# A change to a kernel

A Trainium2 kernel in raw Bass. Each change is traced through the code before it is run; then its result is given, and at the end why.

## The inputs

From the reference program:

~~~python
D_MODEL = 1024
BATCH = 1
SEQ = 256
DEPTH = 2
HEAD_DIM = 64
ROPE_DIM = HEAD_DIM // 4
ROPE_THETA = 500000.0
Q_BLOCK = 128
FOX_HEADS = D_MODEL // (2 * HEAD_DIM)
NSA_HEADS = D_MODEL // (2 * HEAD_DIM)
NSA_KV_GROUPS = 2
NSA_HPG = NSA_HEADS // NSA_KV_GROUPS
CMP_BLOCK = 32
CMP_STRIDE = 16
CMP_HIDDEN = 2 * HEAD_DIM
SLC_BLOCK = 64
SLC_TOPK = 16
WINDOW = 512
DIFF_HEADS = D_MODEL // (2 * HEAD_DIM)
MEM_TOKENS = 256
MEM_HEADS = 4
D_FF = 256 * math.ceil(8 * D_MODEL / 3 / 256)
N_EVEN = (DEPTH + 1) // 2
N_ODD = DEPTH // 2
RMS_EPS = 1e-6
FOX_W = FOX_HEADS * HEAD_DIM
NSA_W = NSA_HEADS * HEAD_DIM
NSA_KV_W = NSA_KV_GROUPS * HEAD_DIM
EVEN_SPLITS = (FOX_W, FOX_W, FOX_W, FOX_HEADS, NSA_W) + (NSA_KV_W,) * 6 + (3 * NSA_HEADS,)
EVEN_IN = sum(EVEN_SPLITS)
MIX_W = FOX_W + NSA_W
DIFF_QK_W = DIFF_HEADS * 2 * HEAD_DIM
DIFF_V_W = DIFF_HEADS * 2 * HEAD_DIM
ODD_IN = 2 * DIFF_QK_W + DIFF_V_W
MEM_W = MEM_HEADS * HEAD_DIM
GRID_W = 64
EPS = 1e-6
NA_HEADS = 8
def setup_inputs(seed=0):
    out = dict(first_inputs(seed))
    for name, value in second_inputs(seed + 1).items():
        if name != "x":
            out[name + "_2"] = value
    return out
def setup_inputs(seed=0):
    import zlib
    import numpy as np
    out = dict(_drawn_inputs(seed))
    spreads = {}
    factors = {'ev_cmp_pos_k': 8.0,
     'ev_cmp_pos_v': 3.152,
     'od_subln_g': 4.622,
     'ffn1_norm_2': 4.678,
     'na_q_norm_2': 8.0,
     'na_k_norm_2': 8.0,
     'na_rpb_2': 26.411,
     'gla_gf_bias_2': 55.808,
     'gla_gb_bias_2': 57.512,
     'gla_out_norm_2': 7.679,
     'mla_cq_norm_2': 8.0,
     'mla_ckv_norm_2': 6.295,
     'mla_q_norm_2': 8.0,
     'mla_k_norm_2': 8.0,
     'ffn2_norm_2': 4.799,
     'gla_gf_up_2': 8.0,
     'gla_gb_up_2': 8.0}
    for name, (base, spread) in spreads.items():
        noise = np.random.default_rng([zlib.crc32(name.encode()), seed]).standard_normal(out[name].shape)
        drawn = base * np.exp(spread * noise) if base else spread * noise
        out[name] = __import__('jax').numpy.asarray(drawn.astype(out[name].dtype))
    for name, factor in factors.items():
        out[name] = (out[name] * factor).astype(out[name].dtype)
    return out
~~~

## The kernel

This version passes the check below. Parts that the changes do not touch are left out, as marked.

~~~python
import itertools
import math
from collections import namedtuple
from contextlib import ExitStack
import numpy as np
import concourse.bass as bass
from concourse import mybir
F32 = mybir.dt.float32
F32R = mybir.dt.float32r
BF16 = mybir.dt.bfloat16
I32 = mybir.dt.int32
ALU = mybir.AluOpType
ACT = mybir.ActivationFunctionType
AX = mybir.AxisListType
P = 128
T = 256
TT = T // P
D = 1024
KD = D // P
HD = 64
# ... lines 21 to 28 left out
NC = (T - CMP_BLOCK) // CMP_STRIDE + 1
D_FF = 2816
MEM_H = 4
# ... lines 32 to 34 left out
EV, at = {}, 0
# ... lines 36 to 39 left out
EV_IN = at
# ... lines 41 to 48 left out
MLA_H, MLA_NOPE, MLA_ROPE, MLA_V = 4, 128, 64, 128
# ... lines 50 to 53 left out
ZC, at = {}, 0
# ... lines 55 to 64 left out
def chunked(width):
    return tuple((c, min(512, width - c)) for c in range(0, width, 512))
TBL_LO = (NA_WIN_R - T // GRID_W) * RPB_C + NA_WIN_C - 1 - (GRID_W - 1)
TBL_HI = (NA_WIN_R - 2 + T // GRID_W) * RPB_C + NA_WIN_C - 1 + GRID_W
TBL_W = TBL_HI - TBL_LO
SLOT = 2048
RAW_SLOTS = 6
HI_SLOTS = 3
# ... lines 73 to 94 left out
    same = (p[:, None] // GLA_CHUNK) == (p[None, :] // GLA_CHUNK)
# ... lines 96 to 100 left out
    half = MLA_ROPE // 2
# ... lines 102 to 115 left out
        arrays.append(np.concatenate(cols, axis=1))
    return (*arrays, where)
def small_arrays(inputs):
    tiles, at_, row_of = [[], []], [0, 0], {}
# ... lines 120 to 152 left out
    def up(self, k=1):
        self.n += k
        return self.sem, k
    def now(self):
        return self.sem, self.n
# ... lines 158 to 163 left out
        self.held = False
        self.drained = start
# ... lines 166 to 171 left out
class Ready:
    def __init__(self, groups, n):
        self.groups, self.n = groups, n
    def upto(self, k):
        return self.groups[min((k - 1) // self.n, len(self.groups) - 1)]
class ByTile:
    def __init__(self, there, later):
# ... lines 179 to 193 stand in the diff
    nk = W.shape[0] // P
    for c, n in chunks:
        kk = nk
        while kk * n > SLOT:
            kk //= 2
        for k0 in range(0, nk, kk):
# ... lines 200 to 202 left out
def memory_units(wk, wv):
    units = []
    for k0 in range(0, KD, KD // 2):
        src = [w[k0 * P:(k0 + KD // 2) * P, :].rearrange("(k p) n -> p k n", p=P) for w in (wk, wv)]
# ... lines 207 to 211 left out
def ffn_units(wg, wu, wd):
    units = []
# ... lines 214 to 225 left out
def weight_stream(a):
    units = []
    for l in range(DEPTH):
        if l % 2 == 0:
            units += gemm_units(a["ev_w_in"][0], FOX_CHUNKS + NSA_CHUNKS)
            later = memory_units(a["ca_wk"][1], a["ca_wv"][1])
            units += memory_units(a["ca_wk"][0], a["ca_wv"][0]) + later[0:1]
            for m in "kv":
                w1 = a[f"ev_cmp_w1_{m}"][0].rearrange("(k p) n -> p k n", p=P)
                units.append(Unit((CMP_BLOCK // 2, P), lambda v, w1=w1: [(v, w1)], split=False))
            units += later[1:2]
            units += half_units(a["ev_w_out"][0], 0) + half_units(a["ev_w_out"][0], KD // 2)
# ... lines 238 to 245 stand in the diff
        gates = [gemm_units(w_in, [(ZC["gates"] + i * D + c, n) for c, n in chunked(D)]) for i in range(3)]
        units += ffn_units(a["ffn1_w1_2"][l], a["ffn1_w3_2"][l], a["ffn1_w2_2"][l])
        units += gemm_units(w_in, IN_CHUNKS)
        units += gates[0] + gemm_units(a["w_br_na_2"][l], chunked(D))
        half = len(gates[1]) // 2
# ... lines 251 to 256 left out
def program(nc, a, const_where, col_of, out):
    ctx = ExitStack()
    with ctx:
        place = {"next": -(-nc.sbuf_base // 32) * 32}
        def sb(name, shape, dt=F32, over=None):
# ... lines 262 to 273 left out
        h_hi = sb("h_hi", [P, KD, T], F32R)
        h_lo = sb("h_lo", [P, KD, T], F32R)
        hT2 = sb("hT2", [P, KD, T])
# ... lines 277 to 285 left out
        gate = sb("gate", [P, TT, D])
        qT = sb("qT", [P, KD, T])
        kT = sb("kT", [P, KD, T])
        cq_hi = sb("cq_hi", [P, 2, T], F32R, over=("z", 768))
# ... lines 290 to 295 stand in the diff
        w_hi = sb("w_hi", [P, HI_SLOTS, SLOT], F32R)
        gain = sb("gain", [P, TT, D])
        oT_hi = sb("oT_hi", [P, KD // 2, T], F32R, over=("o_buf", D))
        oT_lo = sb("oT_lo", [P, KD // 2, T], F32R)
        probs = sb("probs", [P, 2, 2, TT * T], over=("tmp", 0))
# ... lines 301 to 303 left out
        rs = sb("rs", [P, 32])
        jobstat = sb("jobstat", [P, 2, 16])
        rope = sb("rope", [P, 6, TT, ROPE_HALF])
        small = sb("small", [P, 128])
        up = sb("up", [GLA_RANK + 1, 2, T])
# ... lines 309 to 320 left out
        pe_did = signal("pe_did")
        act_did = signal("act_did")
        dve_did = signal("dve_did")
# ... lines 324 to 326 left out
        late_landed = signal("late_landed")
        gain_landed = [signal(f"gain_landed{i}") for i in range(4)]
        slot_landed = [signal(f"slot_landed{i}") for i in range(RAW_SLOTS)]
        out_landed = signal("out_landed")
# ... lines 331 to 339 stand in the diff
            v = (early if name in ("upto", "shift") else const)[0:rows_, c:c + w]
            return v if shape is None else v.rearrange("p (a b) -> p a b", a=shape[0])
        ident = C("ident")
        def marks():
            return Marks(pe_did.now(), act_did.now(), dve_did.now(), pool_did.now())
        def next_bank():
            b = min((b for b in banks if not b.held), key=lambda b: b.released)
            assert b.released < math.inf
            b.released = math.inf
            return b
# ... lines 350 to 359 left out
        def load(i):
            u = units[i]
            n = u.shape[0] * u.shape[1]
            slot = i % RAW_SLOTS
# ... lines 364 to 366 left out
            def _(sp):
                if i >= RAW_SLOTS:
                    sp.wait_ge(*units[i - RAW_SLOTS].used)
                for dst, src in u.parts(u.raw):
                    sp.dma_start(dst, src).then_inc(*slot_landed[slot].up(16))
            u.landed = slot_landed[slot].now()
            u.asked = turn["steps"]
# ... lines 374 to 380 stand in the diff
                @block.vector
                def _(dve):
                    dve.wait_ge(*rounded)
                    dve.tensor_tensor(lo_[:, cs], raw_[:, cs], hi[:, cs].bitcast(F32), ALU.subtract).then_inc(
                        *dve_did.up())
                u.parted = dve_did.now()
            behind = None
            for p0 in range(0, n, n // pieces):
                cs = slice(p0, p0 + n // pieces)
# ... lines 390 to 397 stand in the diff
                behind = cs, act_did.now()
                if pieces > 1:
                    yield True
            low(*behind)
            u.whole = True
            if pieces == 1:
                yield True
        def load_first(n):
# ... lines 406 to 427 stand in the diff
            for steps in (turn["under way"], prepare_steps(pieces)):
                for _ in steps:
                    pass
        def trickle(n=1):
            for _ in range(n):
                if next(turn["under way"], None) is None:
                    turn["under way"] = prepare_steps(PIECES)
                    next(turn["under way"], None)
        def take(ahead=True, pieces=1):
# ... lines 437 to 449 left out
        def to_T(nblk, src, dst, width=P, scale=None, group=2, dst_lo=None, ready=None, fills=0, after=None,
                 times=None):
# ... lines 452 to 456 left out
        def to_T_steps(groups, nblk, src, dst, width=P, scale=None, group=2, dst_lo=None, ready=None, after=None,
                       times=None):
            before = marks() if after is None else after
            for b0 in range(0, nblk, group):
# ... lines 461 to 477 left out
                ps = bank.t[0:width, 0:n * T].rearrange("p (a b) -> p a b", a=n)
                turn["evac"] += 1
                if turn["evac"] % 2 and dst_lo is None:
                    @block.vector
                    def _(dve):
# ... lines 483 to 487 left out
                        if times is not None:
                            dve.tensor_scalar(dst(b0, n), ps, times, None, ALU.mult).then_inc(*dve_did.up())
                        elif scale is None:
                            dve.tensor_copy(dst(b0, n), ps).then_inc(*dve_did.up())
# ... lines 492 to 500 left out
                def _(act):
# ... lines 502 to 506 left out
                    if times is not None:
                        act.activation(dst(b0, n), ps, ACT.Copy, scale=times).then_inc(*act_did.up())
                    elif scale is None:
                        act.copy(dst(b0, n), ps).then_inc(*act_did.up())
# ... lines 511 to 520 left out
                def _(dve):
                    dve.wait_ge(*act_did.now())
                    if scale is None:
                        dve.tensor_tensor(dst_lo(b0, n), ps, dst(b0, n).bitcast(F32),
                                          ALU.subtract).then_inc(*dve_did.up())
                    else:
                        for b in range(n):
                            dve.scalar_tensor_tensor(dst_lo(b0 + b, 1), ps[:, b:b + 1, :], scale(b0 + b),
                                                     dst(b0 + b, 1).bitcast(F32), ALU.mult,
                                                     ALU.subtract).then_inc(*dve_did.up())
# ... lines 531 to 533 left out
        def three_products(pe, out, x_hi, x_lo, u, k, cols_, start, stop):
            pe.matmul(out, x_hi, u.hi[:, k, cols_], start=start, stop=False)
            pe.matmul(out, x_hi, u.lo[:, k, cols_], start=False, stop=False)
            return pe.matmul(out, x_lo, u.hi[:, k, cols_], start=False, stop=stop)
        def unit_steps(h, k0, u, nk, c, n, pair, there, evac, at=None):
# ... lines 539 to 541 left out
        def tile_steps(tt, h, k0, u, nk, c, n, pair, there, evac, at=None):
# ... lines 543 to 576 left out
        def gemm_steps(h, nk, chunks, evac, ready, by_block=False):
# ... lines 578 to 621 left out
        def gemm(h, nk, chunks, evac, ready=None):
            for _ in gemm_steps(h, nk, chunks, evac, ready or marks()):
                pass
        def to_sbuf(dst, r=None, after=None):
# ... lines 626 to 658 left out
        def power(dst, n, scale, squared=None, eps=EPS):
# ... lines 660 to 666 left out
            def _(pool):
                pool.wait_ge(*dve_did.now())
                pool.tensor_tensor(dst, dst, C("minus_half")[:, 0:n], ALU.pow).then_inc(*pool_did.up())
# ... lines 670 to 727 left out
        attended = {}
        def flat(v):
            return v.rearrange("p (j w) -> p j w", j=2)
        def attention(groups, pT, after=None, plan=None):
# ... lines 732 to 818 left out
                                    dve.tensor_scalar(js[:, 4 + 2 * j:6 + 2 * j], peak, g["scale"], -NEG / 100, ALU.mult,
                                                      ALU.min).then_inc(*dve_did.up())
# ... lines 821 to 839 left out
                            act.activation(p, p if g.get("bias") else tile(i, j, tt), ACT.Exp,
                                           bias=js[:, 4 + 2 * j + tt:5 + 2 * j + tt],
                                           scale=(1.0 if g.get("bias") else g["by_row"](j)[:, tt:tt + 1]
                                                  if g.get("by_row") else g["scale"]),
                                           accum_out=js[:, 8 + 2 * j + tt:9 + 2 * j + tt]).then_inc(*act_did.up())
# ... lines 845 to 895 left out
                def _(act):
                    act.wait_ge(*s["turned"][0])
                    act.copy(pT[0:kw, 0, 0:w], s["tbanks"][0].t[0:kw, 0:w]).then_inc(*act_did.up())
                s["tbanks"][0].drained = act_did.now()
                @block.vector
                def _(dve):
                    dve.wait_ge(*s["turned"][1])
                    dve.tensor_copy(pT[0:kw, 1, 0:w], s["tbanks"][1].t[0:kw, 0:w]).then_inc(*dve_did.up())
# ... lines 904 to 947 left out
                    def _(act):
                        act.wait_ge(*full)
                        act.copy(g["out"], bank.t[:, 0:TT * P].rearrange("p (t w) -> p t w", t=TT)).then_inc(*act_did.up())
# ... lines 951 to 955 left out
                def _(act):
                    act.wait_ge(*full)
                    act.copy(hi, bank.t[:, 0:w]).then_inc(*act_did.up())
                @block.vector
                def _(dve):
                    dve.wait_ge(*act_did.now())
                    dve.tensor_tensor(lo, bank.t[:, 0:w], hi.bitcast(F32), ALU.subtract).then_inc(*dve_did.up())
# ... lines 963 to 999 left out
        def ffn(ready, r, finish, following=None):
            before = marks()
            NF = D_FF // FF_CHUNK
            KB = FF_CHUNK // P
# ... lines 1004 to 1067 left out
                def _(dve):
                    dve.wait_ge(*act_did.now())
                    dve.tensor_tensor(ff_lo[:, c % 2, :, :], ps, ff_hi[:, c % 2, :, :].bitcast(F32),
                                      ALU.subtract).then_inc(*dve_did.up())
# ... lines 1072 to 1143 left out
            norm = following()
# ... lines 1145 to 1165 left out
        def begin_norm(src, col, r):
# ... lines 1167 to 1183 left out
            def split_half(tt, half, full, at_):
                ts_ = slice(tt * P, (tt + 1) * P)
                for q in (2 * half, 2 * half + 1):
# ... lines 1187 to 1195 left out
                    def _(dve):
                        dve.wait_ge(*act_did.now())
                        for b in range(2):
                            dve.scalar_tensor_tensor(h_lo[:, k0 + b, ts_], bank.t[:, b * P:(b + 1) * P], gains[b],
                                                     h_hi[:, k0 + b, ts_].bitcast(F32), ALU.mult,
                                                     ALU.subtract).then_inc(*dve_did.up())
                    bank.drained = dve_did.now()
                    there[tt, q] = marks()
            def rstd_tile(tt):
                @block.scalar
                def _(act):
                    act.wait_ge(*start.pool)
                    act.wait_ge(*x_ready[tt][1])
                    act.activation(sq[:, tt, :], src[:, tt, :], ACT.Square,
                                   accum_out=r[:, tt:tt + 1]).then_inc(*act_did.up())
                squares_read["x"] = act_did.now()
                power(r[:, tt:tt + 1], 1, 1.0 / D, act_did.now())
                turn["normed"][tt] = pool_did.now()
            first = {}
            def turn_first():
# ... lines 1216 to 1226 stand in the diff
            return Norm(turn_first, split_first, rest)
        def pre_norm(src, col, r):
            norm = begin_norm(src, col, r)
            norm.turn()
# ... lines 1231 to 1238 left out
        ends = []
        gain_used = [const_landed.now()] * 2
        def load_gain(src):
# ... lines 1242 to 1244 left out
            def _(sp):
                sp.wait_ge(*gain_used[g])
                sp.dma_start(gain[:, g, :], src.partition_broadcast(P)).then_inc(*gain_landed[g].up(16))
            return gain[:, g, :], gain_landed[g].now(), g
        def spare_gain(post_gain):
            return gain[:, 1 - post_gain[2], :]
        class Sublayer:
# ... lines 1252 to 1254 left out
            def leave(self, tt, c, n, bank, full):
                half = c // 512
                @block.scalar
                def _(act):
# ... lines 1259 to 1261 left out
                    act.activation(sq[:, tt, c:c + n], bank.t[:, 0:n], ACT.Square, scale=D ** -0.5,
                                   accum_out=stat[:, 56 + half * 2 + tt:57 + half * 2 + tt]).then_inc(*act_did.up())
# ... lines 1264 to 1273 left out
                def end():
                    self.multiply(tt, c, bank, self.squared)
                    bank.held = False
                    self.finish(tt)
                ends.append(end)
            def summed(self, tt):
                @block.vector
                def _(dve):
                    dve.wait_ge(*self.squared)
                    dve.scalar_tensor_tensor(stat[:, 60 + tt:61 + tt], stat[:, 56 + tt:57 + tt], EPS,
                                             stat[:, 58 + tt:59 + tt], ALU.add, ALU.add).then_inc(*dve_did.up())
                @block.gpsimd
                def _(pool):
                    pool.wait_ge(*dve_did.now())
                    pool.tensor_tensor(stat[:, 60 + tt:61 + tt], stat[:, 60 + tt:61 + tt], C("minus_half")[:, 0:1],
                                       ALU.pow).then_inc(*pool_did.up())
                self.powered[tt] = pool_did.now()
            def multiply(self, tt, c, bank, squared):
                gv, landed, _ = self.gain
                @block.vector
                def _(dve):
                    dve.wait_ge(*squared)
                    dve.wait_ge(*landed)
# ... lines 1297 to 1311 left out
        def rs_of(c):
            return lambda tt: rs[:, c + tt:c + tt + 1]
        def blocks_of(hi, lo, n, first=0):
            return [hi[:, first + k, :] for k in range(n)], [lo[:, first + k, :] for k in range(n)]
        h_in = blocks_of(h_hi, h_lo, KD)
# ... lines 1317 to 1319 left out
        def _(act):
            act.dma_start(const[:, 0:FIRST], a["const"][:, 0:FIRST]).then_inc(*const_landed.up(16))
            act.dma_start(rows[:, :, :], a["rows"]).then_inc(*const_landed.up(16))
        @block.sync
        def _(sp):
            sp.dma_start(x[:, :, :], a["x"][0].rearrange("(t p) d -> p t d", p=P)).then_inc(*const_landed.up(16))
        landed = const_landed.now()
# ... lines 1327 to 1336 left out
        def _(sp):
            sp.dma_start(early[:, :], a["early"]).then_inc(*late_landed.up(16))
            for at_, m in ((0, "k"), (HD, "k"), (2 * HD, "v")):
                sp.dma_start(w2_kv[:, at_:at_ + HD], a[f"ev_cmp_w2_{m}"][0]).then_inc(*late_landed.up(16))
            sp.dma_start(gate[:, :, :], a["mem"][0].rearrange("(t p) d -> p t d", p=P)).then_inc(*late_landed.up(16))
# ... lines 1342 to 1353 left out
        def _(dve):
            dve.wait_ge(*landed)
        @block.gpsimd
        def _(pool):
            pool.memset(rs[:, :], 1.0).then_inc(*pool_did.up())
        @block.scalar
        def _(act):
            act.wait_ge(*pool_did.now())
            act.activation(small[:, 0:1], rs[:, 31:32], ACT.Copy, scale=1.0).then_inc(*act_did.up())
            act.wait_ge(*landed)
        @block.gpsimd
        def _(pool):
            pool.wait_ge(*landed)
        bank = next_bank()
# ... lines 1368 to 1373 left out
        full = pe_did.now()
# ... lines 1375 to 1383 left out
        bank.drained = dve_did.now()
        @block.scalar
        def _(act):
            act.wait_ge(*bank.drained)
        def rotate(v, heads, half, cos, sin, work=sq, before=None):
# ... lines 1389 to 1434 left out
        def _(dve):
            dve.tensor_copy(bf_ident[:, :], ident).then_inc(*dve_did.up())
        def masks():
            @block.vector
            def _(dve):
# ... lines 1440 to 1442 left out
                for m in range(3):
                    rows_ = slice(32 * m, 32 * m + FOX_H)
                    dve.tensor_copy(c_row[rows_, :], ident[rows_, rows_]).then_inc(*dve_did.up())
# ... lines 1446 to 1451 left out
        EVERY = [(0, 0), (0, 1), (1, 0), (1, 1)]
# ... lines 1453 to 1455 left out
        hi = float(np.float32(6.28125))
# ... lines 1457 to 1460 left out
        def rope_tables():
# ... lines 1462 to 1483 left out
            def _(act):
# ... lines 1485 to 1490 left out
                act.activation(small[:, 22:24], small[:, 20:22], ACT.Exp).then_inc(*act_did.up())
            @block.vector
            def _(dve):
# ... lines 1494 to 1500 left out
                dve.tensor_tensor(small[:, 24:25], small[:, 23:24], small[:, 22:23], ALU.subtract).then_inc(*dve_did.up())
# ... lines 1502 to 1512 left out
        def memory_multiply(l, k0, at):
# ... lines 1514 to 1517 left out
            def keep(tt, c, n, bank, full):
                r = rs[:, 28 + tt:29 + tt]
                @block.scalar
                def _(act):
                    act.wait_ge(*full)
                    act.wait_ge(*mem_marks["normed"])
                    act.activation(memory_kv[l][:, tt, :], bank.t[:, 0:n], ACT.Copy, scale=r).then_inc(*act_did.up())
# ... lines 1525 to 1527 left out
        memory_kv = [z[:, :, EV_IN:EV_IN + 2 * MEM_H * HD], gate[:, :, 0:2 * MEM_H * HD]]
        def memory_keys(l):
            to_T(2, lambda b, tt: memory_kv[l][:, tt, b * P:(b + 1) * P], lambda b, n: kT[:, b:b + n, :],
                 after=attended["o"])
        def out_banks():
            acc = {0: banks[4:6], 512: banks[6:8]}
            for pair in acc.values():
                for bank in pair:
                    bank.held = True
            return acc
# ... lines 1538 to 1543 stand in the diff
                               lambda b, n: h_hi[:, k0 + b:k0 + b + n, :], dst_lo=lambda b, n: h_lo[:, k0 + b:k0 + b + n, :],
                               scale=scale, after=after)
            return groups, steps
        def even_mixer(post_gain):
# ... lines 1548 to 1563 left out
                def _(dve):
                    dve.wait_ge(*logged)
                    for m in range(3):
                        dve.tensor_copy(lf3[:, :, 32 * m:32 * m + FOX_H], lfs).then_inc(*dve_did.up())
                there["lf"] = mem_marks["there"] = marks()
            def sum_log_f():
# ... lines 1570 to 1580 left out
                def _(dve):
# ... lines 1582 to 1584 left out
                    dve.scalar_tensor_tensor(c_rest[:, :], decay, -1.0, c3[:, :], ALU.mult,
                                             ALU.subtract).then_inc(*dve_did.up())
# ... lines 1587 to 1590 left out
                    dve.tensor_tensor(c3[64:PARTS_C, :], c_rest[64:PARTS_C, :], c3[64:PARTS_C, :],
                                      ALU.subtract).then_inc(*dve_did.up())
# ... lines 1593 to 1650 left out
            def compress():
# ... lines 1652 to 1679 left out
                        def _(dve):
                            dve.wait_ge(*pe_did.now())
                            dve.tensor_copy(wins[m][:, g, :], bank.t[:, 0:T]).then_inc(*dve_did.up())
# ... lines 1683 to 1703 left out
                    def _(dve):
                        dve.wait_ge(*before.pool)
                        dve.wait_ge(*pe_did.now())
                        dve.tensor_copy(pos_h, bank.t[:, 2 * NC:2 * NC + 1]).then_inc(*dve_did.up())
# ... lines 1708 to 1711 left out
                for m, bank in enumerate(inner_banks):
                    hidden = sq[:, 0, m * 32:m * 32 + 2 * NC]
                    @block.scalar
                    def _(act):
                        act.wait_ge(*positioned)
                        act.activation(hidden, bank.t[:, 0:2 * NC], ACT.Gelu_apprx_tanh,
                                       bias=sq[:, 0, 64 + m:65 + m]).then_inc(*act_did.up())
# ... lines 1719 to 1781 left out
            for hp in range(FOX_H // 2):
                def qk(j, tt, hp=hp):
                    b, n = HD * j, (tt + 1) * P
                    return [(qT[b:b + HD, hp, tt * P:(tt + 1) * P], kT[b:b + HD, hp, 0:n])]
# ... lines 1786 to 1791 left out
            for hp in range(NSA_H // 2):
# ... lines 1793 to 1795 left out
                for m, name in enumerate(("vs", "vw")):
                    def qk(j, tt, hp=hp, block_=4 + 2 * m + g):
                        b = HD * j
                        return [(qT[b:b + HD, 4 + hp, tt * P:(tt + 1) * P], kT[b:b + HD, block_, 0:(tt + 1) * P])]
                    at = EV[name] + g * HD
                    groups.append(dict(qk=qk, n=(P, T), mask=CAUSAL, scale=1.0, kw=P, slots=BEFORE, keys_n=2,
                                       by="halves", v=lambda j, kb, at=at: z[:, kb, at:at + HD], mul=gated(1 + m),
                                       first=(m == 0), last=False, keys=lambda: there["turned"]))
                def qk(j, tt, hp=hp, g=g):
                    b = HD * j
                    return [(qT[b:b + HD, 4 + hp, tt * P:(tt + 1) * P], kcT[b:b + HD, g * NC:(g + 1) * NC])]
                groups.append(dict(qk=qk, n=(NC, NC), mask=SHORT, scale=1.0, kw=NC, slots=BEFORE[0:2], keys_n=1,
                                   by="halves", v=lambda j, kb, g=g: vcmp[0:NC, g * HD:(g + 1) * HD], mul=gated(0),
# ... lines 1809 to 1813 left out
            attention(groups, flat(spare_gain(post_gain)), fox_turned, lambda i: (5, 5) if i < FOX_G else (1, 1))
            gain_used[1 - post_gain[2]] = pe_did.now()
            while fillers:
                fill()
# ... lines 1818 to 1829 stand in the diff
            there, acc = {}, {}
            def evac(tt, c, n, bank, full):
                to_z(tt, c, n, bank, full)
                if tt == TT - 1:
# ... lines 1834 to 1852 left out
            def side():
# ... lines 1854 to 1862 left out
                groups, steps = half_of_o(0, there["normed", 0], lambda b: cols[:, 1, c:c + 1])
# ... lines 1864 to 1868 left out
            for h in range(DIFF_H):
                def qk(j, tt, h=h):
                    b = HD * j
                    return [(qT[b:b + HD, h, tt * P:(tt + 1) * P], kT[b:b + HD, h, 0:(tt + 1) * P])]
                late = h >= DIFF_H // 2
                groups.append(dict(qk=qk, n=(P, T), mask=CAUSAL, scale=1.0, kw=P, slots=BEFORE, keys_n=2, by="rows",
# ... lines 1875 to 1877 left out
                                   values=(lambda: there[2560]) if late else None,
# ... lines 1879 to 1881 left out
            def norm_steps(half):
# ... lines 1883 to 1895 left out
                def _(dve):
                    dve.wait_ge(*squared)
                    for tt in range(TT):
                        dve.tensor_reduce(r[:, tt * HH:(tt + 1) * HH], v[:, tt], AX.X, ALU.add).then_inc(*dve_did.up())
# ... lines 1900 to 1919 left out
            groups[HH + 1]["do"] = lambda: until(2560)
            groups[HH + 3]["do"] = lambda: written(0)
            attention(groups, flat(spare_gain(post_gain)), start, lambda i: (3, 3) if i < HH - 1 else (1, 1))
            gain_used[1 - post_gain[2]] = pe_did.now()
# ... lines 1924 to 1929 stand in the diff
                next(first_half)
            next(first_half)
            groups, steps = half_of_o(KD // 2, there["normed", 1], lambda b: cols[:, 1, c:c + 1])
            for _ in steps:
                pass
            memory_keys(1)
# ... lines 1936 to 1967 stand in the diff
            ffn(ready, rs_of(0), out_.leave)
        bias_h = [gain[:, i // 2, (i % 2) * 512:(i % 2 + 1) * 512].rearrange("p (t k) -> p t k", t=TT)
                  for i in range(4)]
        bias_free = [marks() for _ in range(4)]
# ... lines 1972 to 2008 left out
        def start_gates(before, chunks=chunked(D)):
            def gates(tt, c, n, bank, full):
                @block.scalar
                def _(act):
                    act.wait_ge(*full)
                    act.wait_ge(*gate_used.get((tt, c), before.dve))
                    act.activation(gate[:, tt, c:c + n], bank.t[:, 0:n], ACT.Sigmoid,
                                   scale=rs[:, tt:tt + 1]).then_inc(*act_did.up())
# ... lines 2017 to 2033 left out
                def _(pool):
                    pool.wait_ge(*dve_did.now())
                    pool.wait_ge(*mixed[(tt, c)])
                    pool.tensor_tensor(sum_, sum_, mine, ALU.add).then_inc(*pool_did.up())
# ... lines 2038 to 2041 left out
        def project(l, ready):
# ... lines 2043 to 2045 left out
            normed, loaded = [], []
# ... lines 2047 to 2080 left out
                def qk(j, tt, hp=hp):
                    b = HD * j
                    return [(qT[b:b + HD, hp, tt * P:(tt + 1) * P], kT[b:b + HD, hp, :])]
# ... lines 2084 to 2203 left out
            def _(act):
                act.wait_ge(*pe_did.now())
                act.wait_ge(*before.dve)
                act.activation(dec, bank.t[:, 0:16], ACT.Exp).then_inc(*act_did.up())
# ... lines 2208 to 2411 left out
            def turn():
                to_T(4, lambda b, tt: og[:, tt, b * P:(b + 1) * P], hi_of(y_hi), dst_lo=hi_of(y_lo),
                     scale=lambda b: cols[:, 1, gc:gc + 1], after=Marks(summed.pe, squared, done["gated"], done["powers"]))
                return marks()
# ... lines 2416 to 2622 left out
                def qk(j, tt, hp=hp):
                    rows_, ts_ = slice(j * HD, (j + 1) * HD), slice(tt * P, (tt + 1) * P)
                    return [(qT[rows_, b, ts_], kT[rows_, b, :]) for b in (2 * hp, 2 * hp + 1, MLA_H + hp)]
# ... lines 2626 to 2641 left out
        ready = pre_norm(x, col_of[("ffn1_norm_2", 0)], rs[:, 0:2])
# ... lines 2643 to 2697 left out
    rows, vec, col_of = small_arrays(inputs)
# ... lines 2699 to 2706 left out
~~~

## The check

Each version is built for the chip and then run in the instruction-level simulator with its race detector on. The run must end, and the outputs must be finite and agree with the reference within bounds. A version can fail by a data race, a semaphore race, a deadlock, NaN or inf, wrong values, a read of memory that it has not written, or a refusal by the build. The simulator fills memory that was never written with NaN and refuses most reads of bytes that still belong to an earlier tile.

## Change 1, to the kernel above

~~~diff
--- before.py
+++ after.py
@@ -179,15 +179,16 @@
         self.there, self.rest = there, later
     def upto(self, tt, k):
         return self.there[tt, (k - 1) // 2]
-    def later(self, places=None):
+    def later(self, places=None, between=None):
         if self.rest is not None:
-            self.rest(places)
+            self.rest(places, between)
             self.rest = None
 class Unit:
     def __init__(self, shape, parts, split=True):
         self.shape, self.parts, self.split = shape, parts, split
         self.used = self.landed = None
-        self.whole = False
+        self.whole = self.own = False
+        self.opened = self.before = None
         self.at = self.asked = 0
 def gemm_units(W, chunks):
     units = []
@@ -238,8 +239,10 @@
         else:
             units += gemm_units(a["od_w_in"][0], DIFF_CHUNKS)
             units += half_units(a["od_w_out"][0], 0) + half_units(a["od_w_out"][0], KD // 2)
-        for name in ("ca_wq", "ca_wo"):
-            units += gemm_units(a[name][l], chunked(a[name].shape[2]))
+        units += gemm_units(a["ca_wq"][l], chunked(MEM_H * HD))
+        units[-1].own = True
+        src = a["ca_wo"][l].rearrange("(k p) n -> p k n", p=P)
+        units.append(Unit((MEM_H * HD // P, D), lambda v, src=src: [(v, src)]))
         units += ffn_units(a["ffn_wg"][l], a["ffn_wu"][l], a["ffn_wd"][l])
     for l in range(DEPTH):
         w_in = a["w_in_2"][l]
@@ -290,6 +293,7 @@
         cq_lo = sb("cq_lo", [P, 2, T], F32R, over=("z", ZC["gates"] + 768))
         y_hi = sb("y_hi", [P, KD // 2, T], F32R, over=("hT2", 0))
         y_lo = sb("y_lo", [P, KD // 2, T], F32R, over=("hT2", KD // 2 * T))
+        own_hi = sb("own_hi", [P, SLOT], F32R, over=("hT2", 0))
         tmp = sb("tmp", [P, TT, D])
         raw = sb("raw", [P, RAW_SLOTS, SLOT])
         w_lo = sb("w_lo", [P, RAW_SLOTS, SLOT], F32R, over=("raw", 0))
@@ -331,9 +335,13 @@
         misc_landed = signal("misc_landed")
         units = weight_stream(a)
         split_units = [u for u in units if u.split]
+        rounds = [u for u in split_units if not u.own]
+        for n, u in enumerate(rounds):
+            u.slot, u.before = n % HI_SLOTS, rounds[n - HI_SLOTS] if n >= HI_SLOTS else None
         banks = [Bank(ctx.enter_context(nc.psum_tensor(f"bank{i}", [P, 512], F32)), dve_did.now()) for i in range(8)]
         turn = {"evac": 0, "gain": 0, "taken": 0, "loaded": 0, "parted": 0,
                 "normed": [pool_did.now()] * TT, "under way": iter(()), "gentle": False, "steps": 0, "lag": LAG}
+        own_units = [u for u in units if u.own]
         block = ctx.enter_context(nc.Block())
         def C(name, shape=None, rows_=P):
             c, w = const_where[name]
@@ -374,7 +382,7 @@
         def part(i, pieces=1):
             u = split_units[i]
             n = u.shape[0] * u.shape[1]
-            hi = w_hi[:, i % HI_SLOTS, 0:n]
+            hi = own_hi[:, 0:n] if u.own else w_hi[:, u.slot, 0:n]
             u.hi = hi.rearrange("p (a b) -> p a b", a=u.shape[0])
             raw_, lo_ = (v.rearrange("p a b -> p (a b)") for v in (u.raw, u.lo))
             def low(cs, rounded):
@@ -390,8 +398,13 @@
                 @block.scalar
                 def _(act):
                     act.wait_ge(*u.landed)
-                    if i >= HI_SLOTS:
-                        act.wait_ge(*split_units[i - HI_SLOTS].used)
+                    if u.own:
+                        act.wait_ge(*u.opened.pe)
+                        act.wait_ge(*u.opened.act)
+                        act.wait_ge(*u.opened.dve)
+                        act.wait_ge(*u.opened.pool)
+                    elif u.before is not None:
+                        act.wait_ge(*u.before.used)
                     act.copy(hi[:, cs], raw_[:, cs]).then_inc(*act_did.up())
                 if behind is not None:
                     low(*behind)
@@ -406,22 +419,28 @@
             for _ in range(n):
                 load(turn["loaded"])
                 turn["loaded"] += 1
-        def free(of, n, slots):
-            if n >= len(of) or n < slots:
-                return n < len(of)
-            if of[n - slots].used is None:
+        def slot_free(n):
+            return n < len(units) and (n < RAW_SLOTS or units[n - RAW_SLOTS].used is not None)
+        def may_part(n):
+            if n >= len(split_units) or split_units[n].landed is None:
                 return False
-            if not turn["gentle"] or of is units:
+            u = split_units[n]
+            if u.own:
+                return u.opened is not None
+            if u.before is None:
                 return True
-            return turn["steps"] - of[n - slots].at >= turn["lag"] and turn["steps"] - of[n].asked >= 4 * turn["lag"]
+            if u.before.used is None:
+                return False
+            if not turn["gentle"]:
+                return True
+            return turn["steps"] - u.before.at >= turn["lag"] and turn["steps"] - u.asked >= 4 * turn["lag"]
         def load_more():
-            while free(units, turn["loaded"], RAW_SLOTS):
+            while slot_free(turn["loaded"]):
                 load(turn["loaded"])
                 turn["loaded"] += 1
         def prepare_steps(pieces=1):
             load_more()
-            while (turn["parted"] < len(split_units) and split_units[turn["parted"]].landed is not None
-                   and free(split_units, turn["parted"], HI_SLOTS)):
+            while may_part(turn["parted"]):
                 turn["parted"] += 1
                 yield from part(turn["parted"] - 1, pieces)
         def prepare(pieces=1):
@@ -1216,11 +1235,17 @@
                 first["full"], first["at"] = turn_tile(0, banks[0:4])
             def split_first(half):
                 split_half(0, half, first["full"], first["at"])
-            def later(places):
+            def later(places, between=None):
                 full, at_ = turn_tile(1, places)
+                if between is not None:
+                    rstd_tile(1)
+                    after = between()
                 for half in range(2):
                     split_half(1, half, full, at_)
-                rstd_tile(1)
+                    if between is not None:
+                        after(half)
+                if between is None:
+                    rstd_tile(1)
             def rest():
                 rstd_tile(0)
                 return ByTile(there, later)
@@ -1538,6 +1563,12 @@
         def out_steps(acc, h, k0, ready, leave=None):
             for c in (0, 512):
                 yield from unit_steps(h, k0, take(), KD, c, 512, acc[c], ready if c == 0 else None, leave)
+        def second_half(acc, h, ready, leave):
+            whole = [(c, take()) for c in (0, 512)]
+            for tt in range(TT):
+                for c, u in whole:
+                    yield from tile_steps(tt, h, KD // 2, u, KD, c, 512, acc[c],
+                                          (lambda k: ready) if tt == 0 and c == 0 else None, leave)
         def half_of_o(k0, after, scale=None):
             groups = []
             steps = to_T_steps(groups, KD // 2, lambda b, tt: o_buf[:, tt, (k0 + b) * P:(k0 + b + 1) * P],
@@ -1818,12 +1849,11 @@
             o_in = [a_ + b_ for a_, b_ in zip(blocks_of(oT_hi, oT_lo, KD // 2), blocks_of(h_hi, h_lo, KD // 2, KD // 2))]
             out_ = Sublayer(post_gain)
             acc = out_banks()
-            for k0 in (0, KD // 2):
-                for _ in out_steps(acc, o_in, k0, attended["o"] if k0 else None, out_.leave):
-                    pass
-                if k0 == 0:
-                    memory_keys(0)
-            return out_
+            own_units[0].opened = attended["o"]
+            for _ in out_steps(acc, o_in, 0, None):
+                pass
+            memory_keys(0)
+            return second_half(acc, o_in, attended["o"], out_.leave)
         def diff_mixer(post_gain):
             ready = pre_norm(x, col_of[("pre", 1, 0)], rs[:, 0:2])
             to_z = to_sbuf(lambda tt, c, n: z[:, tt, c:c + n], rs_of(0))
@@ -1924,6 +1954,7 @@
             written(1)
             while "half" not in there:
                 fill()
+            own_units[1].opened = attended["o"]
             acc = out_banks()
             first_half = out_steps(acc, h_in, 0, there["half"])
             for _ in norm_steps(1):
@@ -1936,32 +1967,223 @@
             for _ in first_half:
                 pass
             out_ = Sublayer(post_gain)
-            for _ in out_steps(acc, h_in, KD // 2, groups[-1], out_.leave):
+            return second_half(acc, h_in, groups[-1], out_.leave)
+        def memory_attention(l, products, post_gain):
+            W = MEM_H * HD
+            PAIRS = MEM_H // 2
+            kv = memory_kv[l]
+            scored, peaked, exped, scaled, copied, summed = ({} for _ in range(6))
+            banks_of, turned_in = {}, {}
+            def p_of(tt, hp, j):
+                return probs[:, tt, hp, j * T:(j + 1) * T]
+            def pT_of(tt, hp):
+                return z[:, tt, 512 + hp * 512:1024 + hp * 512]
+            def query(tt, c, n, bank, full):
+                @block.vector
+                def _(dve):
+                    dve.wait_ge(*full)
+                    dve.wait_ge(*turn["normed"][tt])
+                    dve.tensor_scalar(z[:, tt, 0:W], bank.t[:, 0:W], rs[:, tt:tt + 1], HD ** -0.5, ALU.mult,
+                                      ALU.mult).then_inc(*dve_did.up())
+                bank.drained = dve_did.now()
+            def turn_query(tt):
+                bank, ready_q, ts_ = next_bank(), dve_did.now(), slice(tt * P, (tt + 1) * P)
+                @block.tensor
+                def _(pe):
+                    pe.wait_ge(*bank.drained)
+                    pe.wait_ge(*ready_q)
+                    for b in range(PAIRS):
+                        m = pe.transpose(bank.t[:, b * P:(b + 1) * P], z[:, tt, b * P:(b + 1) * P], ident)
+                    m.then_inc(*pe_did.up())
+                @block.scalar
+                def _(act):
+                    act.wait_ge(*pe_did.now())
+                    act.copy(qT[:, 0:PAIRS, ts_],
+                             bank.t[:, 0:W].rearrange("p (a b) -> p a b", a=PAIRS)).then_inc(*act_did.up())
+                bank.drained = act_did.now()
+            def scores(tt):
+                there, ts_ = act_did.now(), slice(tt * P, (tt + 1) * P)
+                for hp in range(PAIRS):
+                    bank = banks_of[tt, hp] = next_bank()
+                    bank.held = True
+                    @block.tensor
+                    def _(pe):
+                        pe.wait_ge(*bank.drained)
+                        pe.wait_ge(*there)
+                        for j in range(2):
+                            r_ = slice(j * HD, (j + 1) * HD)
+                            m = pe.matmul(bank.t[:, j * T:(j + 1) * T], qT[r_, hp, ts_], kT[r_, hp, :],
+                                          start=True, stop=True, skip_group_check=True)
+                        m.then_inc(*pe_did.up())
+                    scored[tt, hp] = pe_did.now()
+            def peak(tt, hp):
+                @block.vector
+                def _(dve):
+                    dve.wait_ge(*scored[tt, hp])
+                    dve.tensor_reduce(jobstat[:, tt, 2 * hp:2 * hp + 2],
+                                      banks_of[tt, hp].t[:, :].rearrange("p (j k) -> p j k", j=2), AX.X, ALU.max,
+                                      negate=True).then_inc(*dve_did.up())
+                peaked[tt, hp] = dve_did.now()
+            def powers(tt, hp):
+                bank = banks_of[tt, hp]
+                @block.scalar
+                def _(act):
+                    act.wait_ge(*peaked[tt, hp])
+                    for j in range(2):
+                        h = 2 * hp + j
+                        act.activation(p_of(tt, hp, j), bank.t[:, j * T:(j + 1) * T], ACT.Exp,
+                                       bias=jobstat[:, tt, h:h + 1], scale=1.0,
+                                       accum_out=jobstat[:, tt, 4 + h:5 + h]).then_inc(*act_did.up())
+                exped[tt, hp] = bank.drained = act_did.now()
+                bank.held = False
+            def normalise(tt, hp):
+                @block.vector
+                def _(dve):
+                    dve.wait_ge(*exped[tt, hp])
+                    dve.reciprocal(jobstat[:, tt, 8 + 2 * hp:10 + 2 * hp],
+                                   jobstat[:, tt, 4 + 2 * hp:6 + 2 * hp]).then_inc(*dve_did.up())
+                    dve.wait_ge(*dve_did.now())
+                    for j in range(2):
+                        h = 8 + 2 * hp + j
+                        dve.tensor_scalar(p_of(tt, hp, j), p_of(tt, hp, j), jobstat[:, tt, h:h + 1], None,
+                                          ALU.mult).then_inc(*dve_did.up())
+                scaled[tt, hp] = dve_did.now()
+            def turn_probs(tt, hp):
+                bank = turned_in[tt, hp] = next_bank()
+                @block.tensor
+                def _(pe):
+                    pe.wait_ge(*bank.drained)
+                    pe.wait_ge(*scaled[tt, hp])
+                    for j in range(2):
+                        for kb in range(2):
+                            n = 2 * j + kb
+                            m = pe.transpose(bank.t[:, n * P:(n + 1) * P], p_of(tt, hp, j)[:, kb * P:(kb + 1) * P], ident)
+                    m.then_inc(*pe_did.up())
+                full = pe_did.now()
+                if hp == 0:
+                    @block.scalar
+                    def _(act):
+                        act.wait_ge(*full)
+                        act.copy(pT_of(tt, hp), bank.t[:, :]).then_inc(*act_did.up())
+                    copied[tt, hp] = bank.drained = act_did.now()
+                    return
+                @block.vector
+                def _(dve):
+                    dve.wait_ge(*full)
+                    dve.tensor_copy(pT_of(tt, hp), bank.t[:, :]).then_inc(*dve_did.up())
+                copied[tt, hp] = bank.drained = dve_did.now()
+            def values(tt):
+                bank, ts_ = next_bank(), slice(tt * P, (tt + 1) * P)
+                @block.tensor
+                def _(pe):
+                    pe.wait_ge(*bank.drained)
+                    for hp in range(PAIRS):
+                        pe.wait_ge(*copied[tt, hp])
+                        for kb in range(2):
+                            for j in range(2):
+                                at, n = W + (2 * hp + j) * HD, 2 * j + kb
+                                m = pe.matmul(bank.t[j * HD:(j + 1) * HD, hp * P:(hp + 1) * P], kv[:, kb, at:at + HD],
+                                              pT_of(tt, hp)[:, n * P:(n + 1) * P], start=(kb == 0), stop=(kb == 1),
+                                              skip_group_check=True)
+                    m.then_inc(*pe_did.up())
+                ps = bank.t[:, 0:W].rearrange("p (a b) -> p a b", a=PAIRS)
+                @block.scalar
+                def _(act):
+                    act.wait_ge(*pe_did.now())
+                    act.copy(h_hi[:, 0:PAIRS, ts_], ps).then_inc(*act_did.up())
+                @block.vector
+                def _(dve):
+                    dve.wait_ge(*act_did.now())
+                    dve.tensor_tensor(h_lo[:, 0:PAIRS, ts_], ps, h_hi[:, 0:PAIRS, ts_].bitcast(F32),
+                                      ALU.subtract).then_inc(*dve_did.up())
+                summed[tt] = bank.drained = dve_did.now()
+            def project(tt, c):
+                bank, ts_ = banks[4 + 2 * (c // 512) + tt], slice(tt * P, (tt + 1) * P)
+                @block.tensor
+                def _(pe):
+                    pe.wait_ge(*bank.drained)
+                    pe.wait_ge(*summed[tt])
+                    pe.wait_ge(*wo.parted)
+                    for k in range(PAIRS):
+                        m = three_products(pe, bank.t[:, :], h_hi[:, k, ts_], h_lo[:, k, ts_], wo, k,
+                                           slice(c, c + 512), k == 0, k == PAIRS - 1)
+                    m.then_inc(*pe_did.up())
+                if tt == TT - 1 and c == 512:
+                    wo.used = pe_did.now()
+                    wo.at = turn["steps"]
+                bank.held = False
+                out_.leave(tt, c, 512, bank, pe_did.now())
+            for _ in range(6):
+                next(products)
+            norm = begin_norm(x, col_of[("pre", l, 2)], rs[:, 0:2])
+            norm.turn()
+            norm.split(0)
+            norm.split(1)
+            for _ in products:
                 pass
-            return out_
-        def memory_attention(l, post_gain):
-            W = MEM_H * HD
-            kv = memory_kv[l]
-            ready = pre_norm(x, col_of[("pre", l, 2)], rs[:, 0:2])
-            gemm(h_in, KD, chunked(W), to_sbuf(lambda tt, c, n: z[:, tt, c:c + n], rs_of(0)), ready)
-            to_T(2, lambda b, tt: z[:, tt, b * P:(b + 1) * P], lambda b, n: qT[:, b:b + n, :], times=HD ** -0.5)
-            groups = []
-            for hp in range(MEM_H // 2):
-                def qk(j, tt, hp=hp):
-                    b = HD * j
-                    return [(qT[b:b + HD, hp, tt * P:(tt + 1) * P], kT[b:b + HD, hp, :])]
-                at = W + 2 * hp * HD
-                groups.append(dict(qk=qk, n=(T, T), scale=1.0, kw=P, slots=EVERY, keys_n=2, by="halves",
-                                   v=lambda j, kb, at=at: kv[:, kb, at + j * HD:at + (j + 1) * HD],
-                                   out=(h_hi[:, hp, :], h_lo[:, hp, :])))
-            attention(groups, flat(spare_gain(post_gain)))
-            gain_used[1 - post_gain[2]] = pe_did.now()
+            for end in ends:
+                end()
+            ends.clear()
+            ready = norm.rest()
+            wq = take(ahead=False)
+            pair = [next_bank() for _ in range(TT)]
+            for bank in pair:
+                bank.held = True
+            def queries(tt):
+                for _ in tile_steps(tt, h_in, 0, wq, KD, 0, W, pair, lambda k: ready.upto(tt, k), query):
+                    pass
+            def first_scores():
+                turn_query(0)
+                scores(0)
+                return lambda hp: peak(0, hp)
+            queries(0)
+            ready.later(None, first_scores)
+            queries(1)
+            powers(0, 0)
+            powers(0, 1)
+            normalise(0, 0)
+            turn_query(1)
+            normalise(0, 1)
+            turn_probs(0, 0)
+            scores(1)
+            turn_probs(0, 1)
+            peak(1, 0)
+            peak(1, 1)
+            powers(1, 0)
+            powers(1, 1)
+            turn["gentle"] = True
+            trickle()
+            values(0)
+            normalise(1, 0)
+            normalise(1, 1)
+            turn_probs(1, 0)
+            turn_probs(1, 1)
+            for bank in banks[4:8]:
+                bank.held = True
             out_ = Sublayer(post_gain)
-            gemm_by_tile(h_in, W // P, chunked(D), out_.leave, attended["o"])
+            turn["gentle"] = False
+            wo = take(ahead=False)
+            turn["gentle"] = True
+            project(0, 0)
+            trickle()
+            project(0, 512)
+            values(1)
+            trickle()
+            project(1, 0)
+            norm = begin_norm(x, col_of[("pre", l, 4)], rs[:, 0:2])
+            norm.turn()
+            norm.split(0)
+            project(1, 512)
+            for end in ends:
+                end()
+            ends.clear()
+            norm.split(1)
+            turn["gentle"] = False
+            attended["o"] = marks()
+            return norm.rest()
         for l in range(DEPTH):
-            (even_mixer if l % 2 == 0 else diff_mixer)(load_gain(a["sandwich_g"][l, 1, :]))
-            memory_attention(l, load_gain(a["sandwich_g"][l, 3, :]))
-            ready = pre_norm(x, col_of[("pre", l, 4)], rs[:, 0:2])
+            products = (even_mixer if l % 2 == 0 else diff_mixer)(load_gain(a["sandwich_g"][l, 1, :]))
+            ready = memory_attention(l, products, load_gain(a["sandwich_g"][l, 3, :]))
             if l == 0:
                 spread_bias(attended["o"].act)
             out_ = Sublayer(load_gain(a["sandwich_g"][l, 5, :]))
~~~

### Trace

1. Hunks in order.
- `ByTile.later` gains `between`; `Unit` gains `own`, `opened`, `before`.
- `ca_wq` unit marked `own`; `ca_wo` becomes one unit of shape (2, 1024).
- New `own_hi` [P, 2048] over `hT2` at 0; `rounds`, `slot`, `before`, `own_units`.
- `part` writes `own_hi` after waits on `u.opened`; `free` is split into `slot_free` and `may_part`.
- `later` reorders `rstd_tile(1)`, `between()`, `split_half(1, ·)`.
- `second_half` is a new generator; both mixers set `opened = attended["o"]` and return it.
- `memory_attention` is rewritten by hand: `z`, `qT`, `kT`, `probs`, `jobstat`, `h_hi`/`h_lo`, PSUM banks, all on `pe_did`, `act_did`, `dve_did`.
- The layer loop takes `ready` from `memory_attention`.

2. Sizes. `ca_wq`: nk = 8, n = 256, 8·256 = 2048, not above `SLOT`, so one unit and `units[-1]` is it. `ca_wo`: 2·1024 = 2048, one slot. `own_hi` is 2048 of the 8·256 = 2048 elements of `hT2`; it aliases, so SBUF does not grow.

3. Who used `hT2` before `own_hi` is written? ScalarE waits on all four marks of `u.opened`, taken from `attended["o"]`. Whether the mixers still use `hT2` after those marks depends in part on left-out lines. `oT_hi` lies over `o_buf`, not `hT2`.

4. `z` columns. `query` writes 0:256; `pT_of` gives 512:1024 for hp 0 and 1024:1536 for hp 1. `memory_kv[0]` starts at `EV_IN` = 512·3 + 8 + 512 + 768 + 24 = 2840; `memory_kv[1]` is in `gate`. The ranges are disjoint. `probs` [P, 2, 2, 512] indexed by `j * T:(j + 1) * T` ends at 512, in bounds.

5. `scores(tt)`. Per hp, one bank takes two matmuls:
`m = pe.matmul(bank.t[:, j * T:(j + 1) * T], qT[r_, hp, ts_], kT[r_, hp, :], ...)` with `r_ = slice(j * HD, (j + 1) * HD)`.
For hp 0: j = 0 reads partitions 0:64, writes bank columns 0:256 on all 128 partitions; j = 1 reads partitions 64:128, writes columns 256:512 on the same 128 partitions. The Trainium skill, TensorE: Matmul & The Clock Gate, states that the row of the tile position comes from where the operands start in SBUF, and that matmuls in distinct row groups run concurrently. So j = 0 is row tile 0 and j = 1 is row tile 64.

6. Is anything between the two writes? The waits `pe.wait_ge(*bank.drained)` and `pe.wait_ge(*there)` stand before the j loop; `m.then_inc` stands after it and is attached to j = 1 only. No wait separates j = 0 from j = 1. The Trainium skill, PSUM — Partial Sum Buffer, states that different row tiles may not access one bank at the same time, that software must synchronise them, and that two such writes into one bank × quadrant raised the collision error at four or more fp32 columns per matmul. Here each writes 256 columns, over all four quadrants. That page also says the guard goes by bank × quadrant, not by address, so the disjoint columns do not help. In-order start and completion do not exclude overlap in time. `skip_group_check=True` adds no wait. This is a PSUM bank conflict, present at hp 0 and 1, tt 0 and 1, in both layers.

7. Written-bits in `scores`: both matmuls have `start=True, stop=True` and nothing accumulates; the second clears bits, not data. Values are unaffected by this point.

8. `values(tt)`. Operands `kv[:, kb, ...]` and `pT_of(...)` span 128 partitions, so one row tile. Outputs go to partitions 0:64 (j = 0) and 64:128 (j = 1): different column tiles, disjoint quadrants. Order for hp 0: (kb0, j0) start clears quadrants 0–1; (kb0, j1) start clears quadrants 2–3; kb 1 accumulates on both. hp 1 starts after the hp 0 groups are finished and clears only bits. Index n = 2j + kb matches `turn_probs`. The accumulation is sound.

9. Readers of one bank by two engines. `peak` (VectorE) precedes `powers` (ScalarE) through `act.wait_ge(*peaked[tt, hp])`. In `values`, `dve.wait_ge(*act_did.now())` orders the subtract after the copy. `turn_probs` has one reader per bank.

10. Chain for tile 0. `query` increments `dve_did`; `turn_query(0)` takes `ready_q = dve_did.now()` after `queries(0)`, which covers it. `scores(0)` takes `act_did.now()` right after the `qT` copy. For tile 1, `turn_query(1)` follows `queries(1)` and `normalise(0, 0)`; `scores(1)` takes `act_did.now()` after the copy in `turn_probs(0, 0)`, a count above the `qT` copy. In `normalise`, `dve.wait_ge(*dve_did.now())` separates the reciprocal from its use as scalar.

11. `kT` blocks 0:2 come from `memory_keys`, whose evacuation alternates between VectorE and ScalarE. `there` is an `act_did` count above the ScalarE copies, and TensorE has waited on `ready_q`, a later `dve_did` count, in `turn_query`. Both writers are covered.

12. `h_hi[:, 0:2, ts_]` is overwritten in `values(0)`; its last readers before that are the tile-0 query matmuls, counted in `pe_did` below the value ScalarE waits for. `values(1)` likewise follows `queries(1)`. Then `norm.split(0)` rewrites tile-0 columns, blocks 0–3, last read by `project(0, 512)`; the TensorE waits of `split_half` are left out. `project(1, 512)` reads tile-1 columns only.

13. `rstd_tile(1)` moves ahead of the splits; it waits on `x_ready[tt][1]` itself, and `query` waits on `turn["normed"][tt]` before reading `rs`. For tt 1 that entry is set in `later`, before `queries(1)` is traced.

14. Banks. `pair` holds two banks whose `held` is not cleared in the printed lines; `tile_steps`, which may clear it, is left out. `later(None, first_scores)` passes `places = None` to `turn_tile`, also left out, so the number of free banks at `next_bank()` in `scores(0)` cannot be formed. `next(products)` six times depends on the yields of `tile_steps`, likewise unseen.

15. `probs` lies over `tmp`, which `Sublayer` may use; its `multiply` and `finish` bodies are left out. `jobstat` and `qT` earlier users end at `attended["o"]`, on which `second_half` waits through `ready`.

16. `may_part`: `before` skips own units, so slot n % 3 is reused by rounds n and n − 3, and `act.wait_ge(*u.before.used)` guards it. `wo.used` is set at the last `project`, which frees raw and hi slots.

17. Weighing. The fault shown by printed lines on every schedule is step 6: two TensorE writes from row tiles 0 and 64 into one bank with no wait between them, first met in `scores(0)`, hp 0, layer 0. Bank exhaustion at build and overlaps on `hT2` or `tmp` rest on unseen lines and rank below. The forecast is a race report for a PSUM bank conflict.

Verdict before the run: it fails with a data race (chance of passing: 22 in 100).

### Result

The version failed with a data race.

~~~text
PsumBankConflict: PSUM bank conflict (core 0): PE WRITE(bank7) and the earlier PE WRITE(bank7) both use PSUM bank 7, partitions 0-31, and nothing orders them: the earlier instruction is PE instruction #958 and engine PE is only synchronized with PE instructions through #957. PSUM collision: two Tensor Engine matmuls from different row tiles (stationary operands at SBUF partitions 0 and 64, tiling mode 64x128) write the same PSUM bank quadrant (partitions 0-127 and 0-127) without ordering. The PE array runs different row tiles of one tiling mode concurrently; on trn2 this is NRT error 1004 (PSUM_COLLISION) at 4 or more fp32 columns per matmul and silently wrong sums at 1-2 columns.
Prior Instruction I-4219 :  PE Matmult wait:S[act_did]>=227 out=[dt.float32@bank7_set:[[512, 128], [1, 256]]] in=[dt.float32@kT_64_set:[[2048, 64], [1, 256]], dt.float32@qT_63_set:[[2048, 64], [1, 128]]] start_tensor_calc=True stop_tensor_calc=True tile_size=(64, 128) tile_position=(0, 0) 
Current Instruction I-4220 :  PE Matmult out=[dt.float32@bank7_set+256:[[512, 128], [1, 256]]] in=[dt.float32@kT_64_set+131072:[[2048, 64], [1, 256]], dt.float32@qT_63_set+131072:[[2048, 64], [1, 128]]] start_tensor_calc=True stop_tensor_calc=True tile_size=(64, 128) tile_position=(64, 0)  update:S[pe_did]++1
~~~

## Trying a fix

Step 6 found it: instructions I-4219 and I-4220 are the `j` = 0 and `j` = 1 matmuls of `scores`, row tiles 0 and 64, both into bank7. TensorE must wait for the first's completion. The `values` matmuls use one row tile and need no change.

~~~diff
--- before.py
+++ after.py
@@ -2013,7 +2013,8 @@
                         for j in range(2):
                             r_ = slice(j * HD, (j + 1) * HD)
-                            m = pe.matmul(bank.t[:, j * T:(j + 1) * T], qT[r_, hp, ts_], kT[r_, hp, :],
-                                          start=True, stop=True, skip_group_check=True)
-                        m.then_inc(*pe_did.up())
+                            if j:
+                                pe.wait_ge(*pe_did.now())
+                            pe.matmul(bank.t[:, j * T:(j + 1) * T], qT[r_, hp, ts_], kT[r_, hp, :],
+                                      start=True, stop=True, skip_group_check=True).then_inc(*pe_did.up())
                     scored[tt, hp] = pe_did.now()
             def peak(tt, hp):
~~~

Each matmul now carries its own increment, and the second waits for the first's count, so the two writes into a bank are ordered in both layers. `scored` is read after both increments and still covers the pair. PSUM and SBUF use stay the same. The main risk is a later fault in the rewritten attention that the stop at I-4220 hid, for instance over `hT2` or in `project`, whose surroundings are left out. Chance of passing: 66 in 100.

The patched version passed the check.

The run confirms that the wait inside the `j` loop removes the reported conflict and that the check finds no second fault; the patched version was not run on a chip. The patch cures the fault: the second matmul of each pair starts only after the first's completion count. It gives up the overlap of the two row tiles that separate banks would leave open. No other printed line needs the same mending.

## Why change 1 failed

The rule is in the Trainium skill, PSUM — Partial Sum Buffer: different row tiles must not access one bank at the same time, and software must keep them apart. The fault is real on a chip too: that page reports the collision error from four fp32 columns per matmul, and these write 256. Before the change these scores went through the shared `attention`, whose score matmuls are left out.

The trace in hindsight. Steps 5 and 6 decided it. Step 4 has a wrong sum: 512·3 + 8 + 512 + 768 + 24 is 2848, not 2840; the ranges are disjoint all the same. In step 12, `project(0, 512)` reads only blocks 0 and 1, since `PAIRS` is 2; blocks 2 and 3 were last read by the query matmuls. Step 15 fits layer 0 only as worded: in layer 1 `second_half` gets `groups[-1]` as `ready`, not `attended["o"]`. Step 1 omits `pool_did`, on whose count `query` waits through `turn["normed"][tt]`. None of these slips bears on the fault.

Steps 3, 12, 14 and 15 stopped at left-out lines. Step 11 rests on `to_T`, of which lines are left out; each call of `memory_keys` turns its two blocks as one group, so one engine evacuates them. Step 17's "layer 0" is likely but not named in the message.

The build succeeded, so `next_bank()` found banks and `places = None` was accepted. The patched version changes none of `own_hi` over `hT2`, `probs` over `tmp`, the six `next(products)` calls or `norm.split(0)`, and still holds two score banks per tile. Its pass closes those doubts for the simulator only.

To carry over. When a change lets two matmuls write the same quadrant of one PSUM bank, compare the SBUF start partitions of their operands: different row tiles of one tiling mode, such as 0 and 64 here, need separate banks or, between them, a wait for the first's completion or an explicit drain, even with disjoint output columns.
